# A change to a kernel

A Trainium2 kernel in raw Bass. Each change is traced through the code before it is run; then its result is given, and at the end why.

## The inputs

From the reference program:

~~~python
D_MODEL = 1024
BATCH = 1
SEQ = 256
DEPTH = 2
N_MEM = 256
ATT_GROUPS = ((128, 1), (512, 4), (2048, 16))
N_ATT_GROUPS = len(ATT_GROUPS)
ATT_HEADS = 4
ATT_HEAD_DIM = 128
ATT_WIDTH = ATT_HEADS * ATT_HEAD_DIM
Q_BLOCK = 128
HGRN_EXPAND = 128
HGRN_WIDTH = D_MODEL
HGRN_HEADS = HGRN_WIDTH // HGRN_EXPAND
HGRN_CHUNK = 64
D_FF = 2816
X_HEADS = 4
X_HEAD_DIM = D_MODEL // X_HEADS
ROPE_THETA = 10000.0
EPS = 1e-6
IN_SIZES = (N_ATT_GROUPS * ATT_WIDTH,) * 3 + (HGRN_WIDTH,) * 4 + (D_MODEL,) * 2
N_IN = sum(IN_SIZES)
HEAD_DIM = 64
D_MIX = D_MODEL
N_HEADS_A = 4
N_HEADS_B = 4
N_HEADS_C = D_MIX // HEAD_DIM - N_HEADS_A - N_HEADS_B
ROPE_DIM = HEAD_DIM // 4
ROPE_THETA_2 = 500000.0
MOBA_BLOCK = 256
MOBA_TOPK = 3
DSA_TOPK = 256
IDX_HEADS = 8
IDX_DIM = 64
N_MOD = 9
RMS_EPS = 1e-6
NEG = -1e30
D_IN = sum(SPLIT_SIZES)
_drawn_inputs = setup_inputs
def setup_inputs(seed=0):
    out = dict(first_inputs(seed))
    for name, value in second_inputs(seed + 1).items():
        if name != "x":
            out[name + "_2"] = value
    return out
def setup_inputs(seed=0):
    import zlib
    import numpy as np
    out = dict(_drawn_inputs(seed))
    spreads = {}
    factors = {'ffn1_norm': 3.086,
     'hgrn_head_norm': 4.608,
     'xattn_norm': 8.0,
     'mem_norm': 7.478,
     'ffn2_norm': 3.87,
     'qk_g_2': 8.0,
     'out_g_2': 4.01}
    for name, (base, spread) in spreads.items():
        noise = np.random.default_rng([zlib.crc32(name.encode()), seed]).standard_normal(out[name].shape)
        drawn = base * np.exp(spread * noise) if base else spread * noise
        out[name] = __import__('jax').numpy.asarray(drawn.astype(out[name].dtype))
    for name, factor in factors.items():
        out[name] = (out[name] * factor).astype(out[name].dtype)
    return out
~~~

## The kernel

This version passes the check below. Parts that the changes do not touch are left out, as marked.

~~~python
from contextlib import ExitStack
import numpy as np
import concourse.bass as bass
from concourse import mybir
F32 = mybir.dt.float32
F32R = mybir.dt.float32r
BF16 = mybir.dt.bfloat16
I32 = mybir.dt.int32
U8 = mybir.dt.uint8
ACT = mybir.ActivationFunctionType
ALU = mybir.AluOpType
AX = mybir.AxisListType
P = 128
T = 256
# ... lines 15 to 21 left out
NG = len(GROUPS)
HEADS = 4
# ... lines 24 to 29 left out
HIGHS = 3
# ... lines 31 to 34 left out
MIX = FFN_A + FFN_TILES
M_F, M_Q, M_I = MIX, MIX + 4, MIX + 8
M_QK, M_V = MIX + 12, MIX + 24
M_OG, M_GA, M_GB = MIX + 30, MIX + 34, MIX + 38
M_YB, M_YA = MIX + 42, MIX + 46
# ... lines 40 to 96 left out
def program(nc, x_t, mem_t, pos, stream, ada, vec, con, lmask, out):
    with ExitStack() as ctx:
# ... lines 99 to 111 left out
        val = sb("val", [P, 2, NG * HEADS * DH])
# ... lines 113 to 123 left out
        prob_t = sb("prob_t", [P, NG, 3 * P])
        def at(name, shape, offset, dt=F32):
# ... lines 126 to 133 left out
        o_hi = at("o_hi", [P, KD, T], hq_at, F32R)
        o_lo = at("o_lo", [P, KD, T], hi_at, F32R)
        att_hi = at("att_hi", [P, HEADS, T], hb_at, F32R)
        att_lo = at("att_lo", [P, HEADS, T], hb_at + HEADS * T * 4, F32R)
# ... lines 138 to 161 left out
        ps = ctx.enter_context(nc.psum_tensor("ps", [P, 8, 512], F32))
        def C(at, n):
            return con_sb[:, at:at + n]
        ident, ones = C(C_ID, P), C(C_ONE, P)
# ... lines 166 to 169 left out
        for name in (
            "dve_chain", "act_chain", "pool_chain", "w_hi_ready", "w_lo_ready", "merged_hi", "mem_hi_ready", "att_hi_ready", "o_hi_ready", "silu_done", "hidden_step", "prod_done", "x_ready", "sq_ready",
            "ss_ready", "var_ready", "rstd_ready", "h_ready", "evac_done", "forget_exp", "forget_ready", "log_ready",
            "cumsum_ready", "decay_arg", "decay_exp", "e_ready", "level_done", "level_used", "a_zeroed", "rot_done",
            "rot_scaled", "rope_done", "o_done", "o_sq", "o_copied", "o_ss", "o_var", "o_rstd", "o_ready", "scores_done",
            "scores_read", "max_ready", "exp_ready", "probs_ready", "pt_done", "pt_ready", "pv_done",
            "att_ready", "yb_used", "ya_used", "merged", "mem_ready", "store", "load", "vec_ready",
# ... lines 177 to 183 left out
        S = type("S", (), s)
# ... lines 185 to 191 left out
        def high(act, l, block, p):
# ... lines 193 to 197 left out
            nc.scalar.activation(w_hi[:, p % HIGHS, :], ring[:, p % RING, :], ACT.Copy).then_inc(S.w_hi_ready, 1)
        def low(dve, block, p):
            if p >= (TILES_1, TILES_2)[block - 1]:
                return
            dve.wait_ge(S.w_hi_ready, p + 1)
            nc.vector.tensor_tensor(ring_lo[:, p % RING, :], ring[:, p % RING, :],
                                    w_hi[:, p % HIGHS, :].bitcast(F32), ALU.subtract).then_inc(S.w_lo_ready, 1)
# ... lines 205 to 211 left out
        def both(pair, k, a=0, b=T):
            return pair[0][:, k, a:b], pair[1][:, k, a:b]
        def project(pe, p, bank, src, second=None):
            pe.wait_ge(S.w_lo_ready, p + 1)
            for n in range(2):
                for k in range(KD):
                    if second and n == 0 and k == KD // 2:
                        pe.wait_ge(*second)
                    mm = triple(ps[:, bank, n * T:(n + 1) * T], weights(p, k * T + n * P, k * T + (n + 1) * P),
                                both(src, k), k == 0, k == KD - 1)
            mm.then_inc(S.tile_done, 1)
# ... lines 223 to 374 left out
        def ffn_dve(dve, l, layers, block, p0, f):
# ... lines 376 to 386 left out
            low(dve, block, p0 + HIGHS)
            gated(0, 1)
            low(dve, block, p0 + HIGHS + 1)
            ada_product(dve, l, layers, PER_FFN * f, 0)
            for i in range(1, CHUNKS):
                t = 3 * i - 1
                low(dve, block, p0 + t + HIGHS)
                gated(i, t + 1)
                low(dve, block, p0 + t + HIGHS + 1)
                low(dve, block, p0 + t + HIGHS + 2)
                ada_product(dve, l, layers, PER_FFN * f, i)
            low(dve, block, p0 + FFN_TILES - 1 + HIGHS)
        def residual(dve, p_last, bank, scale, then=None):
# ... lines 400 to 437 left out
            def _(act):
                chain = Chain(act, S.act_chain)
                act.wait_ge(S.vec_ready, 1)
                act.wait_ge(S.decay_arg, 1)
                nc.scalar.preload_act_table_set("natural_log_exp_and_others")
                nc.scalar.activation(lb[:], lb[:], ACT.Exp).then_inc(S.decay_exp, 1)
                act.wait_ge(S.mem_loaded, 16)
                norm_act(act, chain, 0, 0, e_buf[0], mem)
                act.wait_ge(S.load, 32)
                nc.scalar.activation(silu_c[:], vec_sb[:, VEC_C:VEC_C + KD], ACT.Silu)
                act.wait_ge(S.rot_scaled, 1)
                nc.scalar.activation(sin1[:], sin1[:], ACT.Sin)
                nc.scalar.activation(cos1[:], cos1[:], ACT.Sin)
            @block.vector
            def _(dve):
                chain = Chain(dve, S.dve_chain)
                dve.wait_ge(S.load, 32)
                lbv = vec_sb[:, VEC_LB:VEC_LB + DEPTH * KD].rearrange("p (l k) -> p l k", l=DEPTH)
                top = small[:, 0:KD]
                chain(nc.vector.tensor_tensor(top, lbv[:, 0, :], lbv[:, 1, :], ALU.max))
                nc.vector.tensor_tensor(lb[:], lbv, top.unsqueeze(1).broadcast_to([P, DEPTH, KD]),
                                        ALU.subtract).then_inc(S.decay_arg, 1)
                ang, turn = rope_a[:, 0, :], rope_b[:, 0, :]
                chain(nc.vector.tensor_copy(ang, pos_i[:]))
                chain(nc.vector.tensor_scalar(ang, ang, vec_sb[:, VEC_INV:VEC_INV + 1], None, ALU.mult))
                whole = 1.5 * 2.0 ** 23
                c1 = 6.28125
                c2 = float(np.float32(np.round((TWO_PI - c1) * 2.0 ** 21) / 2.0 ** 21))
                c3 = TWO_PI - c1 - c2
                for table, quarter in ((sin1, 0.0), (cos1, 0.25)):
                    chain(nc.vector.tensor_scalar(turn, ang, 1 / TWO_PI, quarter, ALU.mult, ALU.add))
                    chain(nc.vector.tensor_scalar(turn, turn, whole, None, ALU.add))
                    chain(nc.vector.tensor_scalar(turn, turn, whole, None, ALU.subtract))
                    chain(nc.vector.scalar_tensor_tensor(out=table[:], in0=turn, scalar=-c1, in1=ang,
                                                         op0=ALU.mult, op1=ALU.add))
                    for c in (c2, c3):
                        chain(nc.vector.scalar_tensor_tensor(out=table[:], in0=turn, scalar=-c, in1=table[:],
                                                             op0=ALU.mult, op1=ALU.add))
                    chain(nc.vector.tensor_scalar(table[:], table[:], quarter * TWO_PI, None, ALU.add))
                    pi = float(np.nextafter(np.float32(np.pi), np.float32(0)))
                    chain(nc.vector.tensor_scalar(table[:], table[:], pi, -pi, ALU.min, ALU.max))
                nc.vector.memset(small[:, 15:16], 0.0).then_inc(S.rot_scaled, 1)
                rstd_dve(dve, chain, 0)
                nc.vector.tensor_tensor(mem[:], mem[:], rstd[:].unsqueeze(1).broadcast_to([P, KD, T]), ALU.mult)
                dve.wait_ge(S.decay_exp, 1)
                chain(nc.vector.tensor_tensor(top, lb[:, 0, :], lb[:, 1, :], ALU.add))
                chain(nc.vector.reciprocal(top, top))
                chain(nc.vector.tensor_tensor(lb[:], lb[:], top.unsqueeze(1).broadcast_to([P, DEPTH, KD]), ALU.mult))
                chain(nc.vector.tensor_tensor(lb[:, 1, :], lb[:, 0, :], lb[:, 1, :], ALU.add))
                chain(nc.vector.tensor_tensor(lb[:, 1, :], lb[:, 1, :], lb[:, 0, :], ALU.subtract))
                chain(nc.vector.tensor_tensor(lb[:, 0, :], lb[:, 0, :], lb[:, 0, :], ALU.subtract))
                dve.wait_ge(S.lm_loaded, 16)
                nc.vector.tensor_copy(lm[:].rearrange("p a b -> p (a b)"),
                                      e_buf[1][:].rearrange("p k t -> p (k t)")[:, 0:LEVELS * P])
        nc.all_engine_barrier(sems_to_clear=layer_sems)
        levels = [P >> i for i in range(LEVELS)]
        b_flat = hb[:].rearrange("p k t -> p (k t)")
        hq_flat = hq[:].rearrange("p k t -> p (k t)")
        hi_flat = hi[:].rearrange("p a v -> p (a v)")
# ... lines 497 to 502 stand in the diff
            ffn_pe(pe, FFN_A, 0, 0)
            pe.wait_ge(S.x_ready, 4)
            norm_pe(pe, 1, e_buf[0])
            pe.wait_ge(S.ada_done, PER_FFN)
            ada_pe(pe)
            pe.wait_ge(S.h_ready, 4)
            for n in range(12):
                if n >= 3:
                    pe.wait_ge(S.evac_done, n - 2)
                (project_tok if n >= 8 else project)(pe, MIX + n, n % 3, h2)
            def rotate(n):
                pe.wait_ge(S.evac_done, 12 + n + 1)
                if n == 0:
                    pe.wait_ge(S.mod_ready, 2)
                if n >= 1:
                    pe.wait_ge(S.rot_scaled, n)
                nc.tensor.matmul(ps[:, 3, :], C(C_R1, P), qk[:, 2 * n:2 * n + 2, :].rearrange("p k t -> p (k t)"),
                                 start=True, stop=True).then_inc(S.rot_done, 1)
            def level(i):
                if i < LEVELS:
                    pe.wait_ge(S.e_ready, i + 1)
                sta, mov = (e_buf[i % 2], e_buf[i % 2]) if i < LEVELS else (hk, hq)
                for g in range(2):
                    if i >= 1:
                        pe.wait_ge(S.level_used, 2 * (i - 1) + g + 1)
                    for hd in range(4 * g, 4 * g + 4):
                        j = hd % 4
                        if i == 0:
                            mm = nc.tensor.matmul(ps[:, 4 + 2 * g, j * P:(j + 1) * P], sta[:, hd, 0:P],
                                                  mov[:, hd, P:T], start=True, stop=True)
                            continue
                        for t in range(2):
                            at = (j % 2) * T + t * P
                            mm = nc.tensor.matmul(ps[:, 4 + 2 * g + j // 2, at:at + P],
                                                  sta[:, hd, t * P:(t + 1) * P], mov[:, hd, t * P:(t + 1) * P],
                                                  start=True, stop=True)
                    mm.then_inc(S.level_done, 1)
            for i in range(LEVELS + 1):
                for n in (2 * i, 2 * i + 1):
                    pe.wait_ge(S.evac_done, 12 + n - 2)
                    (project if n < 12 else project_tok)(pe, M_QK + n, (12 + n) % 3, h2)
                    if 1 <= n <= 12:
                        rotate(n - 1)
                if i == LEVELS:
                    pe.wait_ge(S.cumsum_ready, 1)
                level(i)
            def gate_tile(n):
                pe.wait_ge(S.evac_done, 30 + n - 1 if n >= 2 else 30)
                project(pe, M_OG + n, n % 2, h2)
            gate_tile(0)
            gate_tile(1)
            for hd in range(HG):
                if hd % 4 == 0:
                    pe.wait_ge(S.level_used, 2 * LEVELS + hd // 4 + 1)
                o = ps[:, 4 + hd // 2, (hd % 2) * T:(hd % 2 + 1) * T]
                v = slice(hd * P, (hd + 1) * P)
                nc.tensor.matmul(o, hi[:, 0, v], a_hg[:, hd, 0:2, :].rearrange("p a t -> p (a t)"),
                                 start=True, stop=False, skip_group_check=True)
                mm = nc.tensor.matmul(o[:, P:T], hi[:, 1, v], a_hg[:, hd, 2, :], start=False, stop=True,
                                      skip_group_check=True)
                if hd % 4 == 3:
                    mm.then_inc(S.o_done, 1)
            gate_tile(2)
            gate_tile(3)
            for b in range(4):
                if b % 2 == 0:
                    pe.wait_ge(S.o_copied, b // 2 + 1)
                mm = nc.tensor.matmul(ps[:, 4 + b, :], ones, hq[:, 2 * b:2 * b + 2, :].rearrange("p k t -> p (k t)"),
                                      start=True, stop=True)
            mm.then_inc(S.o_ss, 1)
            gate_tile(4)
# ... lines 574 to 583 stand in the diff
                    mm = nc.tensor.matmul(ps[:, 5 + g // 2, (g % 2) * T:(g % 2 + 1) * T], q[:, P:T], k,
                                          start=True, stop=True)
                mm.then_inc(S.scores_done, 1)
            def flip(hd):
# ... lines 588 to 603 stand in the diff
                                     skip_group_check=True)
                    mm = nc.tensor.matmul(o[:, P:T], val[:, 1, v], prob_t[:, g, T:T + P], start=False,
                                          stop=(g == NG - 1), skip_group_check=True)
                mm.then_inc(S.pv_done, 1)
            n = 5
            for hd in range(HEADS):
                scores(hd)
                gate_tile(n)
                n += 1
                if hd >= 1:
                    weigh(hd - 1)
                if hd < 3:
                    gate_tile(n)
# ... lines 617 to 627 stand in the diff
            pe.wait_ge(S.evac_done, 42)
            for j in range(2):
                p = M_YA + j
                pe.wait_ge(S.w_lo_ready, p + 1)
                for n in range(4):
                    for k in range(HEADS):
                        mm = triple(ps[:, 2 * j + n // 2, (n % 2) * T:(n % 2 + 1) * T],
                                    weights(p, k * 512 + n * P, k * 512 + (n + 1) * P),
                                    both((att_hi, att_lo), k), k == 0, k == HEADS - 1)
                mm.then_inc(S.tile_done, 1)
            pe.wait_ge(S.mem_ready, 1)
            for n in range(2):
                pe.wait_ge(S.yb_used, n + 1)
                project(pe, M_KV0 + n, 4 + n, (mem_hi, mem_lo))
            pe.wait_ge(S.merged, 2)
            for b in range(4):
                project(pe, M_OUT + b, b, h2)
            for n in range(2, 8):
                if n < 4:
                    pe.wait_ge(S.yb_used, n + 1)
                else:
                    pe.wait_ge(S.evac_done, 42 + n - 3)
                if n == 4:
                    pe.wait_ge(S.x_ready, 8)
                    norm_pe(pe, 2, e_buf[0])
                (project if n < 4 else project_tok)(pe, M_KV1 + n - 2, 4 + n % 4, (mem_hi, mem_lo))
            pe.wait_ge(S.h_ready, 6)
            pe.wait_ge(S.rstd_ready, 3)
            for b in range(4):
                project(pe, X_Q + b, b, h2)
            def x_scores(hd):
                pe.wait_ge(S.evac_done, 50 + hd + 1)
                if hd < 2:
                    pe.wait_ge(S.evac_done, 50)
                else:
                    pe.wait_ge(S.scores_read, 2 * HEADS + hd - 1)
                for t in range(2):
                    for k in range(2):
                        mm = nc.tensor.matmul(ps[:, 4 + hd % 2, t * T:(t + 1) * T],
                                              qk[:, 8 + 2 * hd + k, t * P:(t + 1) * P], qk[:, 2 * hd + k, :],
                                              start=(k == 0), stop=(k == 1))
                mm.then_inc(S.scores_done, 1)
            def x_flip(hd):
                pe.wait_ge(S.probs_ready, HEADS + hd + 1)
                if hd >= 2:
                    pe.wait_ge(S.pt_ready, HEADS + hd - 1)
                for kt in range(2):
                    for t in range(2):
                        mm = nc.tensor.transpose(ps[:, 6 + hd % 2, kt * T + t * P:kt * T + (t + 1) * P],
                                                 prob[hd % 2][:, t * T + kt * P:t * T + (kt + 1) * P], ident)
                mm.then_inc(S.pt_done, 1)
            def x_weigh(hd):
                pe.wait_ge(S.pt_ready, HEADS + hd + 1)
                pt = prob_t[:].rearrange("p a b -> p (a b)")
                for dt in range(2):
                    for kt in range(2):
                        c = hd * XHD + dt * P
                        mm = nc.tensor.matmul(ps[:, hd, dt * T:(dt + 1) * T], val[:, kt, c:c + P],
                                              pt[:, (hd % 2) * 512 + kt * T:(hd % 2) * 512 + (kt + 1) * T],
# ... lines 687 to 690 left out
            for hd in range(HEADS):
                x_flip(hd)
                if hd + 2 < HEADS:
                    x_scores(hd + 2)
                x_weigh(hd)
            pe.wait_ge(S.att_ready, 2 * HEADS)
            for b in range(4):
                project(pe, X_O + b, 4 + b, h2)
# ... lines 699 to 701 left out
        def one_act(act, l):
# ... lines 703 to 709 left out
            norm_act(act, chain, 1, 4, e_buf[0])
            def evac(p, out, bank, func=ACT.Copy, scale=1.0):
                act.wait_ge(S.tile_done, p + 1)
                src = ps[:, bank, :]
                if len(out.shape) == 3:
                    src = src.rearrange("p (a t) -> p a t", a=2)
                nc.scalar.activation(out, src, func, scale=scale).then_inc(S.evac_done, 1)
                high(act, l, 1, p + HIGHS)
            for n in range(4):
                evac(M_F + n, hk[:, 2 * n:2 * n + 2, :], n % 3, ACT.Exp, -1.0)
            for n in range(4):
                evac(M_Q + n, hq[:, 2 * n:2 * n + 2, :], (4 + n) % 3, ACT.Copy, P ** -0.5)
            evac(M_I, hi[:, :, 0:T], 8 % 3)
            nc.scalar.preload_act_table_set("natural_log_exp_and_others")
            act.wait_ge(S.forget_ready, 1)
            nc.scalar.activation(hb[:], hb[:], ACT.Ln).then_inc(S.log_ready, 1)
            for n in range(1, 4):
                evac(M_I + n, hi[:, :, n * T:(n + 1) * T], (8 + n) % 3)
            def decay(i):
                act.wait_ge(S.decay_arg, i + 1)
                nc.scalar.activation(e_buf[i % 2][:], e_buf[i % 2][:], ACT.Exp).then_inc(S.decay_exp, 1)
            for i in range(LEVELS + 1):
                if i < LEVELS:
                    decay(i)
                for n in (2 * i, 2 * i + 1):
                    dst = qk[:, 2 * n:2 * n + 2, :] if n < 12 else val[:, :, (n - 12) * T:(n - 11) * T]
                    evac(M_QK + n, dst, (12 + n) % 3)
            def gate(n):
                if n < 4:
                    if n == 0:
                        act.wait_ge(S.e_ready, LEVELS)
                    evac(M_OG + n, hb[:, 2 * n:2 * n + 2, :], n % 2, ACT.Silu)
                else:
                    buf = e_buf[0] if n >= 8 else e_buf[1]
                    if n == 4:
                        act.wait_ge(S.level_done, 2 * LEVELS)
                    evac(M_OG + n, buf[:, 2 * (n % 4):2 * (n % 4) + 2, :], n % 2, ACT.Tanh, 0.5)
            gate(0)
            gate(1)
            for g in range(2):
                act.wait_ge(S.o_done, g + 1)
                act.wait_ge(S.level_done, 2 * LEVELS + 2)
                part = ps[:, 4 + 2 * g:6 + 2 * g, :].rearrange("p b (a t) -> p (b a) t", a=2)
                nc.scalar.activation(hk[:, 4 * g:4 * g + 4, :], part, ACT.Copy)
                nc.scalar.activation(hq[:, 4 * g:4 * g + 4, :], part, ACT.Square).then_inc(S.o_copied, 1)
            gate(2)
            gate(3)
            nc.scalar.preload_act_table_set("natural_log_exp_and_others")
            act.wait_ge(S.o_var, 1)
            chain(nc.scalar.activation(hi_flat, hq_flat, ACT.Ln))
            nc.scalar.activation(hi_flat, hi_flat, ACT.Exp, scale=-0.5).then_inc(S.o_rstd, 1)
            gate(4)
            def exps(hd):
                act.wait_ge(S.max_ready, hd + 1)
                p = prob[hd % 2]
                nc.scalar.activation(p[:, 0:3 * P], p[:, 0:3 * P], ACT.Exp, bias=small[:, 0:1],
                                     accum_out=small[:, 2:3])
                nc.scalar.activation(p[:, 3 * P:], p[:, 3 * P:], ACT.Exp, bias=small[:, 1:2],
                                     accum_out=small[:, 3:4]).then_inc(S.exp_ready, 1)
            def flipped(hd):
# ... lines 770 to 780 stand in the diff
                gate(n)
                n += 1
                if hd >= 1:
                    weighed(hd - 1)
                if hd < 3:
                    gate(n)
                    n += 1
                flipped(hd)
            weighed(HEADS - 1)
            act.wait_ge(S.vec_ready, 1)
            for k in range(KD):
                ins = nc.scalar.activation(mem_hi[:, k, :], mem[:, k, :], ACT.Copy,
                                           scale=v_now[:, V1_MEM + k:V1_MEM + k + 1])
            ins.then_inc(S.mem_hi_ready, 1)
            for b in range(4):
                act.wait_ge(S.tile_done, M_YB + b + 1)
                high(act, l, 1, M_YB + b + HIGHS)
            for j in range(2):
                act.wait_ge(S.tile_done, M_YA + j + 1)
                high(act, l, 1, M_YA + j + HIGHS)
            for j in range(2):
                act.wait_ge(S.ya_used, 2 + j + 1)
                nc.scalar.activation(h_hi[:, 4 * j:4 * j + 4, :], e_buf[1][:, 4 * j:4 * j + 4, :],
                                     ACT.Copy).then_inc(S.merged_hi, 1)
            def kv_evac(n):
                p = M_KV0 + n if n < 2 else M_KV1 + n - 2
                dst = qk[:, 2 * n:2 * n + 2, :] if n < 4 else val[:, :, (n - 4) * T:(n - 3) * T]
                evac(p, dst, 4 + n % 4)
            kv_evac(0)
            kv_evac(1)
            for b in range(4):
                act.wait_ge(S.tile_done, M_OUT + b + 1)
                high(act, l, 1, M_OUT + b + HIGHS)
            def kv_early():
                for n in range(2, 4):
                    kv_evac(n)
            norm_act(act, chain, 2, 8, e_buf[0], between=kv_early)
            for n in range(4, 8):
                kv_evac(n)
            for n in range(4):
                evac(X_Q + n, qk[:, 8 + 2 * n:10 + 2 * n, :], n)
            def x_exps(hd):
                act.wait_ge(S.max_ready, HEADS + hd + 1)
                p = prob[hd % 2]
                for t in range(2):
                    ins = nc.scalar.activation(p[:, t * T:(t + 1) * T], p[:, t * T:(t + 1) * T], ACT.Exp,
                                               bias=small[:, 4 * (hd % 2) + t:4 * (hd % 2) + t + 1],
                                               accum_out=small[:, 4 * (hd % 2) + 2 + t:4 * (hd % 2) + 3 + t])
                ins.then_inc(S.exp_ready, 1)
            def x_flipped(hd):
                act.wait_ge(S.pt_done, HEADS + hd + 1)
                if hd >= 2:
                    act.wait_ge(S.pv_done, HEADS + hd - 1)
                pt = prob_t[:].rearrange("p a b -> p (a b)")
                nc.scalar.activation(pt[:, (hd % 2) * 512:(hd % 2 + 1) * 512], ps[:, 6 + hd % 2, :],
                                     ACT.Copy).then_inc(S.pt_ready, 1)
            def x_weighed(hd):
                act.wait_ge(S.pv_done, HEADS + hd + 1)
                nc.scalar.activation(h_hi[:, 2 * hd:2 * hd + 2, :],
                                     ps[:, hd, :].rearrange("p (a t) -> p a t", a=2),
                                     ACT.Copy).then_inc(S.att_hi_ready, 1)
            x_exps(0)
            for hd in range(HEADS):
                if hd + 1 < HEADS:
# ... lines 845 to 852 left out
        def one_dve(dve, l):
# ... lines 854 to 859 left out
            norm_dve(dve, chain, 0, 0, v_now[:, V1_FFN1:V1_FFN1 + KD],
                     between=lambda: low(dve, 1, FFN_A))
            for j in range(1, HIGHS):
                low(dve, 1, FFN_A + j)
# ... lines 864 to 868 left out
            for n in range(4):
                low(dve, 1, M_F + n + HIGHS)
            dve.wait_ge(S.evac_done, 4)
            chain(nc.vector.tensor_scalar(hk[:], hk[:], 1.0, None, ALU.add))
            for hd in range(HG):
                ins = nc.vector.reciprocal(hk[:, hd, :], hk[:, hd, :])
                if hd == 2:
                    low(dve, 1, M_Q + HIGHS)
                if hd == 5:
                    low(dve, 1, M_Q + 1 + HIGHS)
            chain(ins)
            low(dve, 1, M_Q + 2 + HIGHS)
# ... lines 881 to 885 left out
            low(dve, 1, M_Q + 3 + HIGHS)
# ... lines 887 to 890 left out
            low(dve, 1, M_I + HIGHS)
# ... lines 892 to 925 left out
                nc.vector.tensor_tensor(hi_, hi_, halves(hq, half)[1], ALU.mult).then_inc(S.e_ready, 1)
            def gather(i):
                if i == 0:
                    dve.wait_ge(S.a_zeroed, 1)
                for g in range(2):
                    dve.wait_ge(S.level_done, 2 * i + g + 1)
                    if i == 0:
                        ins = nc.vector.tensor_copy(a_hg[:, 4 * g:4 * g + 4, 1, :],
                                                    ps[:, 4 + 2 * g, :].rearrange("p (a t) -> p a t", a=4))
                    else:
                        src = ps[:, 4 + 2 * g:6 + 2 * g, :].rearrange("p b (a two t) -> p (b a) two t", a=2, two=2)
                        for t in range(2):
                            ins = nc.vector.copy_predicated(
                                a_hg[:, 4 * g:4 * g + 4, 2 * t, :],
                                lm[:, i - 1, :].unsqueeze(1).broadcast_to([P, 4, P]), src[:, :, t, :])
                    ins.then_inc(S.level_used, 1)
            def rot_scale(n):
                dve.wait_ge(S.rot_done, n + 1)
                if n >= 1:
                    dve.wait_ge(S.rope_done, n)
                nc.vector.tensor_tensor(rope_b[:], ps[:, 3, :].rearrange("p (a t) -> p a t", a=2),
                                        sin1[:].unsqueeze(1).broadcast_to([P, 2, T]),
                                        ALU.mult).then_inc(S.rot_scaled, 1)
            args(0)
            for n in range(1, 4):
                low(dve, 1, M_I + n + HIGHS)
            for i in range(LEVELS + 1):
                if i >= 1:
                    gather(i - 1)
                if 0 <= 2 * i - 2 < 12:
                    rot_scale(2 * i - 2)
                if i < LEVELS:
                    factors(i)
                if i + 1 < LEVELS:
                    args(i + 1)
                low(dve, 1, M_QK + 2 * i + HIGHS)
                if 0 <= 2 * i - 1 < 12:
                    rot_scale(2 * i - 1)
                low(dve, 1, M_QK + 2 * i + 1 + HIGHS)
            gather(LEVELS)
            for n in range(4):
                low(dve, 1, M_OG + n + HIGHS)
            hk_flat = hk[:].rearrange("p k t -> p (k t)")
            dve.wait_ge(S.o_ss, 1)
            nc.vector.tensor_scalar(hq_flat, ps[:, 4:8, :].rearrange("p b t -> p (b t)"), 1.0 / P, EPS,
                                    ALU.mult, ALU.add).then_inc(S.o_var, 1)
            low(dve, 1, M_OG + 4 + HIGHS)
            def o_gated():
                dve.wait_ge(S.evac_done, 34)
                for hd in range(HG):
                    ins = nc.vector.scalar_tensor_tensor(out=hk[:, hd, :], in0=hk[:, hd, :],
                                                         scalar=v_now[:, V1_HEAD + hd:V1_HEAD + hd + 1],
                                                         in1=hb[:, hd, :], op0=ALU.mult, op1=ALU.mult)
                chain(ins)
            def o_scaled():
                dve.wait_ge(S.o_rstd, 1)
                refine(chain, hi_flat, hq_flat)
                chain(nc.vector.tensor_tensor(hk_flat, hk_flat, hi_flat, ALU.mult))
            def o_split():
                chain(nc.vector.tensor_copy(o_hi[:], hk[:]))
# ... lines 986 to 992 stand in the diff
                dve.wait_ge(S.scores_done, count + 1)
                for src, lo, hi_ in parts:
                    if mask is None:
                        ins = nc.vector.tensor_scalar(p[:, lo:hi_], src, scale, None, ALU.mult)
                    else:
                        ins = nc.vector.scalar_tensor_tensor(out=p[:, lo:hi_], in0=src, scalar=scale,
                                                             in1=mask[:, lo:hi_], op0=ALU.mult, op1=ALU.add)
                    if mask is not None:
                        ins.then_inc(S.scores_read, 1)
                if mask is None:
                    ins.then_inc(S.scores_read, 1)
                    dve.wait_ge(S.scores_read, 2 * HEADS + hd + 1)
                    cuts = ((0, T), (T, 2 * T))
                else:
                    dve.wait_ge(S.scores_read, 2 * (hd + 1))
                    cuts = ((0, 3 * P), (3 * P, 9 * P))
                for t, (lo, hi_) in enumerate(cuts):
                    ins = nc.vector.tensor_reduce(small[:, at + t:at + t + 1], p[:, lo:hi_], AX.X, ALU.max,
                                                  negate=True)
                ins.then_inc(S.max_ready, 1)
            def normalise(hd, count, at, cuts):
                p = prob[hd % 2]
                dve.wait_ge(S.exp_ready, count + 1)
                chain(nc.vector.reciprocal(small[:, at + 2:at + 4], small[:, at + 2:at + 4]))
                for t, (lo, hi_) in enumerate(cuts):
                    ins = nc.vector.tensor_scalar(p[:, lo:hi_], p[:, lo:hi_], small[:, at + 2 + t:at + 3 + t],
                                                  None, ALU.mult)
                ins.then_inc(S.probs_ready, 1)
            for hd in range(HEADS):
                parts = ((ps[:, 4, 0:3 * P], 0, 3 * P),
                         (ps[:, 5:7, :].rearrange("p b t -> p (b t)")[:, 0:6 * P], 3 * P, 9 * P))
                if hd >= 2:
                    dve.wait_ge(S.pt_done, hd - 1)
                soften(hd, parts, hd, C(C_M1, 9 * P), DH ** -0.5, 0)
# ... lines 1027 to 1035 stand in the diff
            dve.wait_ge(S.mem_hi_ready, 1)
            for k in range(KD):
                ins = nc.vector.scalar_tensor_tensor(out=mem_lo[:, k, :], in0=mem[:, k, :],
                                                     scalar=v_now[:, V1_MEM + k:V1_MEM + k + 1],
                                                     in1=mem_hi[:, k, :].bitcast(F32), op0=ALU.mult, op1=ALU.subtract)
            ins.then_inc(S.mem_ready, 1)
            dve.wait_ge(S.evac_done, 42)
            for b in range(4):
                dve.wait_ge(S.tile_done, M_YB + b + 1)
                part = e_buf[0][:, 2 * b:2 * b + 2, :].rearrange("p k t -> p (k t)")
                nc.vector.scalar_tensor_tensor(out=part, in0=part, scalar=1.0, in1=ps[:, 4 + b, :],
                                               op0=ALU.add, op1=ALU.mult).then_inc(S.yb_used, 1)
                low(dve, 1, M_YB + b + HIGHS)
            dve.wait_ge(S.yb_used, 4)
            for j in range(2):
                dve.wait_ge(S.tile_done, M_YA + j + 1)
                part = e_buf[1][:, 4 * j:4 * j + 4, :].rearrange("p k t -> p (k t)")
                nc.vector.scalar_tensor_tensor(out=part, in0=part, scalar=1.0,
                                               in1=ps[:, 2 * j:2 * j + 2, :].rearrange("p b t -> p (b t)"),
                                               op0=ALU.add, op1=ALU.mult).then_inc(S.ya_used, 1)
                dve.wait_ge(S.ya_used, 2 * j + 1)
                nc.vector.tensor_tensor(part, part, e_buf[0][:, 4 * j:4 * j + 4, :].rearrange("p k t -> p (k t)"),
                                        ALU.add).then_inc(S.ya_used, 1)
                low(dve, 1, M_YA + j + HIGHS)
            for j in range(2):
                dve.wait_ge(S.merged_hi, j + 1)
                nc.vector.tensor_tensor(h_lo[:, 4 * j:4 * j + 4, :], e_buf[1][:, 4 * j:4 * j + 4, :],
                                        h_hi[:, 4 * j:4 * j + 4, :].bitcast(F32), ALU.subtract).then_inc(S.merged, 1)
            for n in range(2):
                low(dve, 1, M_KV0 + n + HIGHS)
            residual(dve, lambda b: M_OUT + b, 0, 0.5, lambda b: low(dve, 1, M_OUT + b + HIGHS))
            def kv_lows():
                low(dve, 1, M_KV1 + HIGHS)
                low(dve, 1, M_KV1 + 1 + HIGHS)
            norm_dve(dve, chain, 2, 8, v_now[:, V1_X:V1_X + KD], between=kv_lows)
            for n in range(2, 6):
                low(dve, 1, M_KV1 + n + HIGHS)
            for b in range(4):
                low(dve, 1, X_Q + b + HIGHS)
            x_cuts = ((0, T), (T, 2 * T))
            def x_soften(hd):
                if hd >= 2:
                    dve.wait_ge(S.pt_done, HEADS + hd - 1)
                soften(hd, ((ps[:, 4 + hd % 2, :], 0, 2 * T),), HEADS + hd, None, XHD ** -0.5, 4 * (hd % 2))
            def x_low(hd):
                dve.wait_ge(S.att_hi_ready, HEADS + hd + 1)
                nc.vector.tensor_tensor(h_lo[:, 2 * hd:2 * hd + 2, :], ps[:, hd, :].rearrange("p (a t) -> p a t", a=2),
                                        h_hi[:, 2 * hd:2 * hd + 2, :].bitcast(F32),
                                        ALU.subtract).then_inc(S.att_ready, 1)
            x_soften(0)
            for hd in range(HEADS):
                if hd == 0:
                    x_soften(1)
                normalise(hd, HEADS + hd, 4 * (hd % 2), x_cuts)
                if 1 <= hd < HEADS - 1:
                    x_soften(hd + 1)
                if hd >= 1:
                    x_low(hd - 1)
            x_low(HEADS - 1)
            residual(dve, lambda b: X_O + b, 4, 1.0, lambda b: low(dve, 1, X_O + b + HIGHS))
# ... lines 1096 to 1164 left out
        pt2 = prob_t
# ... lines 1166 to 1171 left out
        def two_pe(pe, l):
# ... lines 1173 to 1180 left out
            def tile(n):
# ... lines 1182 to 1193 left out
                else:
                    project(pe, p, n % 3, h2)
# ... lines 1196 to 1221 left out
            for t in range(2):
                mm = nc.tensor.transpose(ps[:, 2, T + t * P:T + (t + 1) * P], fq[:, 4, t * P:(t + 1) * P], ident)
# ... lines 1224 to 1260 left out
            def flip(n):
                pe.wait_ge(S.probs_ready, n + 1)
                if n >= 1:
                    pe.wait_ge(S.pt_ready, n)
                for c, at in enumerate((0, P, 2 * P)):
                    mm = nc.tensor.transpose(ps[:, 6, c * P:(c + 1) * P], prob_2[n % 2][:, at:at + P], ident)
# ... lines 1267 to 1287 left out
            def pair_sums(j):
                pe.wait_ge(S.o_sq, j + 1)
                if j >= 1:
                    pe.wait_ge(S.o_var, j)
# ... lines 1292 to 1296 left out
            for i in range(HEADS_2 + 3):
# ... lines 1298 to 1306 left out
                if 0 <= n < HEADS_2:
                    weigh(n, pt2[:, n % 2, :], n * HD, 0, S.pt_ready, S.pv_done)
# ... lines 1309 to 1311 left out
            pe.wait_ge(S.o_ready, HEADS_2 // 2)
            for b in range(4):
                project(pe, Z_O + b, b, h2)
# ... lines 1315 to 1317 left out
        def two_act(act, l):
# ... lines 1319 to 1326 left out
            def evac(n):
# ... lines 1328 to 1330 left out
                if n == 2:
                    nc.scalar.activation(fq[:, 4, :], ps[:, 2, 0:T], ACT.Copy).then_inc(S.evac_done, 1)
                elif n < 2:
                    nc.scalar.activation(fq[:, 2 * n:2 * n + 2, :], src, ACT.Copy).then_inc(S.evac_done, 1)
                elif n < 7:
# ... lines 1336 to 1340 left out
                    nc.scalar.activation(fq[:, at:at + 2, :], src, ACT.Copy).then_inc(S.evac_done, 1)
                elif n < 11:
                    nc.scalar.activation(val[:, :, (n - 7) * T:(n - 6) * T], src, ACT.Copy).then_inc(S.evac_done, 1)
                else:
                    at = 13 + 2 * (n - 11)
                    nc.scalar.activation(fq[:, at:at + 2, :], src, ACT.Copy).then_inc(S.evac_done, 1)
# ... lines 1347 to 1357 left out
            nc.scalar.activation(w_idx[:].rearrange("p (t n) -> p t n", t=2),
                                 ps[:, 2, T:2 * T].rearrange("p (t n) -> p t n", t=2)[:, :, HD:HD + IDX],
                                 ACT.Copy).then_inc(S.wi_ready, 1)
            act.wait_ge(S.rope_done, 3)
            nc.scalar.activation(fq[HD:P, 4, :], fq[0:HD, 4, :], ACT.Copy).then_inc(S.ki_ready, 1)
# ... lines 1363 to 1388 left out
            def flipped(n):
# ... lines 1390 to 1392 left out
                nc.scalar.activation(pt2[:, n % 2, :], ps[:, 6, 0:3 * P], ACT.Copy).then_inc(S.pt_ready, 1)
                act.wait_ge(S.arg_ready, n + 1)
                nc.scalar.activation(st[:, 6 + n % 2, :], st[:, 6 + n % 2, :], ACT.Exp).then_inc(S.a_ready, 1)
            def pair_out(j):
# ... lines 1397 to 1399 left out
                nc.scalar.activation(hk_pairs[:, j, :, :], src, ACT.Copy)
                nc.scalar.activation(e_buf[0][:, 2 * j:2 * j + 2, :], src, ACT.Square).then_inc(S.o_sq, 1)
            def pair_rstd(j):
                act.wait_ge(S.o_var, j + 1)
                r = e_buf[0][:, 2 * j:2 * j + 2, :]
                chain(nc.scalar.activation(r, e_buf[1][:, 2 * j:2 * j + 2, :], ACT.Ln))
                nc.scalar.activation(r, r, ACT.Exp, scale=-0.5).then_inc(S.o_rstd, 1)
# ... lines 1407 to 1422 left out
        def two_dve(dve, l):
# ... lines 1424 to 1438 left out
            norm_dve(dve, chain, 0, 0, parts[1], parts[0], between=lambda: low(dve, 2, FFN_C))
            for j in range(1, HIGHS):
                low(dve, 2, FFN_C + j)
# ... lines 1442 to 1473 left out
            low(dve, 2, Z_QI + HIGHS)
            for j in range(N_ROPE):
                if j < NORMED:
                    low(dve, 2, Z_QI + j + 1 + HIGHS)
                rope(j)
                if j >= NORMED:
                    low(dve, 2, Z_QI + j + 1 + HIGHS)
# ... lines 1481 to 1497 left out
            for r in range(TOPK // 8):
# ... lines 1499 to 1508 left out
                if r % 3 == 2:
                    low(dve, 2, Z_V + 1 + r // 3 + HIGHS)
# ... lines 1511 to 1513 left out
            for n in range(3, 8):
                low(dve, 2, Z_V + n + HIGHS)
# ... lines 1516 to 1552 left out
            def pair_var(j):
                dve.wait_ge(S.o_ss, j + 1)
                nc.vector.tensor_scalar(e_buf[1][:, 2 * j:2 * j + 2, :].rearrange("p k t -> p (k t)"), ps[:, 3, :],
                                        1.0 / HD, EPS, ALU.mult, ALU.add).then_inc(S.o_var, 1)
            def pair_scaled(j):
                dve.wait_ge(S.o_rstd, j + 1)
# ... lines 1559 to 1567 left out
                nc.vector.tensor_tensor(h_lo_pairs[:, j, :, :], hk_pairs[:, j, :, :],
                                        h_hi_pairs[:, j, :, :].bitcast(F32), ALU.subtract).then_inc(S.o_ready, 1)
# ... lines 1570 to 1582 left out
            residual(dve, lambda b: Z_O + b, 0, parts[5], lambda b: low(dve, 2, Z_O + b + HIGHS))
# ... lines 1584 to 1687 left out
def layer_one(a, l):
    w = a["w_in"][l]
    aw = NG * HEADS * DH
# ... lines 1691 to 1696 left out
    tiles += list(a["w_att_branch"][l].reshape(HEADS, P, 2, 512).transpose(2, 1, 0, 3).reshape(2, P, TILE))
# ... lines 1698 to 1708 left out
    part, at = {}, 0
# ... lines 1710 to 1763 left out
~~~

## The check

Each version is built for the chip and then run in the instruction-level simulator with its race detector on. The run must end, and the outputs must be finite and agree with the reference within bounds. A version can fail by a data race, a semaphore race, a deadlock, NaN or inf, wrong values, a read of memory that it has not written, or a refusal by the build. The simulator fills memory that was never written with NaN and refuses most reads of bytes that still belong to an earlier tile. The race detector takes semaphore waits and drains, with what follows from them, as order. Queue order serves between TensorE's matmuls and transposes, except in the row-tile case below; on another engine it does not order a compute instruction's write after an earlier compute instruction's read, whatever the distance. It also counts as data races, when nothing orders them, two engines on one PSUM bank and 32-partition quadrant, reads included; two matmuls from different row tiles of one tiling mode into one bank and quadrant; and two Pool instructions in which different Q7 cores both read or both write the same 16 partitions, the cores being counted from each operand's start partition. A wait on an engine's compute instruction covers its earlier compute instructions. Most reads of SBUF or PSUM bytes last written under another tensor's name are refused, padding included.

## Change 1, to the kernel above

~~~diff
--- before.py
+++ after.py
@@ -497,6 +497,8 @@
         def halves(buf, half):
             v = buf[:].rearrange("p k (g two c) -> p (k g) two c", two=2, c=half)
             return v[:, :, 0, :], v[:, :, 1, :]
+        def flipped_block(j):
+            return ps[:, 2 + j // 4, (j % 4) * P:(j % 4 + 1) * P] if j < 8 else ps[:, 7, T:T + P]
         def one_pe(pe, l):
             norm_pe(pe, 0, e_buf[0])
             ada_pe(pe)
@@ -574,10 +576,9 @@
             def scores(hd):
                 if hd == 0:
                     pe.wait_ge(S.rope_done, 12)
-                    pe.wait_ge(S.o_rstd, 1)
+                    pe.wait_ge(S.o_var, 1)
                 else:
                     pe.wait_ge(S.scores_read, 2 * hd)
-                    pe.wait_ge(S.pt_ready, hd)
                 for g in range(NG):
                     q, k = qk[:, g * HEADS + hd, :], qk[:, (NG + g) * HEADS + hd, :]
                     nc.tensor.matmul(ps[:, 4, g * P:(g + 1) * P], q[:, 0:P], k[:, 0:P], start=True, stop=True)
@@ -588,16 +589,17 @@
                 pe.wait_ge(S.probs_ready, hd + 1)
                 if hd >= 1:
                     pe.wait_ge(S.pt_ready, hd)
+                    pe.wait_ge(S.att_ready, hd)
                 p = prob[hd % 2]
                 for g in range(NG):
                     for c, at in enumerate((g * P, 3 * P + g * T, 3 * P + g * T + P)):
-                        mm = nc.tensor.transpose(ps[:, 2 + g, c * P:(c + 1) * P], p[:, at:at + P], ident)
+                        mm = nc.tensor.transpose(flipped_block(3 * g + c), p[:, at:at + P], ident)
                 mm.then_inc(S.pt_done, 1)
             def weigh(hd):
                 pe.wait_ge(S.pt_ready, hd + 1)
                 if hd >= 1:
                     pe.wait_ge(S.att_ready, hd)
-                o = ps[:, 7, (hd % 2) * T:(hd % 2 + 1) * T]
+                o = ps[:, 7, 0:T]
                 for g in range(NG):
                     v = slice((g * HEADS + hd) * DH, (g * HEADS + hd + 1) * DH)
                     nc.tensor.matmul(o, val[:, 0, v], prob_t[:, g, 0:T], start=(g == 0), stop=False,
@@ -617,11 +619,10 @@
                     n += 1
                 flip(hd)
             pe.wait_ge(S.scores_read, 2 * HEADS)
+            pe.wait_ge(S.o_ready, 1)
+            project(pe, M_YB, 4, (o_hi, o_lo))
             weigh(HEADS - 1)
-            pe.wait_ge(S.o_ready, 1)
-            for b in (0, 1, 2):
-                if b == 0:
-                    pe.wait_ge(S.pt_ready, HEADS)
+            for b in (1, 2):
                 project(pe, M_YB + b, 4 + b, (o_hi, o_lo))
             pe.wait_ge(S.att_ready, HEADS)
             project(pe, M_YB + 3, 7, (o_hi, o_lo))
@@ -770,11 +771,12 @@
                 act.wait_ge(S.pt_done, hd + 1)
                 if hd >= 1:
                     act.wait_ge(S.pv_done, hd)
-                nc.scalar.activation(prob_t[:], ps[:, 2:5, 0:3 * P], ACT.Copy).then_inc(S.pt_ready, 1)
+                pt = prob_t[:].rearrange("p a b -> p (a b)")
+                nc.scalar.activation(pt[:, 0:8 * P], ps[:, 2:4, :].rearrange("p b t -> p (b t)"), ACT.Copy)
+                nc.scalar.activation(pt[:, 8 * P:], flipped_block(8), ACT.Copy).then_inc(S.pt_ready, 1)
             def weighed(hd):
                 act.wait_ge(S.pv_done, hd + 1)
-                nc.scalar.activation(att_hi[:, hd, :], ps[:, 7, (hd % 2) * T:(hd % 2 + 1) * T],
-                                     ACT.Copy).then_inc(S.att_hi_ready, 1)
+                nc.scalar.activation(att_hi[:, hd, :], ps[:, 7, 0:T], ACT.Copy).then_inc(S.att_hi_ready, 1)
             n = 5
             for hd in range(HEADS):
                 exps(hd)
@@ -986,7 +988,7 @@
                 nc.vector.tensor_tensor(o_lo[:], hk[:], o_hi[:].bitcast(F32), ALU.subtract).then_inc(S.o_ready, 1)
             def att_low(hd):
                 dve.wait_ge(S.att_hi_ready, hd + 1)
-                nc.vector.tensor_tensor(att_lo[:, hd, :], ps[:, 7, (hd % 2) * T:(hd % 2 + 1) * T],
+                nc.vector.tensor_tensor(att_lo[:, hd, :], ps[:, 7, 0:T],
                                         att_hi[:, hd, :].bitcast(F32), ALU.subtract).then_inc(S.att_ready, 1)
             def soften(hd, parts, count, mask, scale, at):
                 p = prob[hd % 2]
@@ -1027,9 +1029,9 @@
                 if hd < 3:
                     (o_gated, o_scaled, o_split)[hd]()
                 normalise(hd, hd, 0, ((0, 3 * P), (3 * P, 9 * P)))
-                low(dve, 1, M_OG + 5 + 2 * hd + HIGHS)
                 if hd >= 1:
                     att_low(hd - 1)
+                low(dve, 1, M_OG + 5 + 2 * hd + HIGHS)
                 if hd < 3:
                     low(dve, 1, M_OG + 6 + 2 * hd + HIGHS)
             att_low(HEADS - 1)
~~~

### Trace

1. Hunks in order.
 - New helper `flipped_block(j)`: j 0..7 in PSUM banks 2 and 3, j 8 in bank 7 columns 256:384.
 - `scores`: head 0 waits `o_var` in place of `o_rstd`; later heads lose `pt_ready`.
 - `flip`: new wait on `att_ready`; output moves from banks 2,3,4 to the helper's blocks.
 - `weigh`: output fixed at bank 7 columns 0:256.
 - PE tail: `project(pe, M_YB, 4, ...)` moves ahead of `weigh(3)`; the `pt_ready` wait on `HEADS` goes.
 - `flipped`: two ACT copies, one increment. `weighed` and `att_low`: bank 7 columns 0:256.
 - DVE loop: `att_low(hd - 1)` moves ahead of one `low`.

2. Helper and shapes. Transpose j = 3g+c lands in bank 2+j//4 at column (j%4)*128. j=0 is bank 2 col 0, j=4 is bank 3 col 0, j=7 is bank 3 col 384, j=8 is bank 7 col 256. The first copy flattens banks 2 and 3 to 1024 columns, so block j sits at `pt` column 128j; the second fills 1024:1152. `weigh` reads `prob_t[:, g, 0:T]` and `prob_t[:, g, T:T + P]`, which flatten to 384g + 0..383, that is blocks 3g, 3g+1, 3g+2. All 1152 columns are written and the order matches. Each transpose is 128 fp32 columns inside one bank. ACT may read PSUM and write SBUF. The helper is defined beside `halves`, visible to `one_pe` and `one_act`, and collides with no printed name.

3. Does scores(0) overwrite something once `o_rstd` is dropped? It writes banks 4, 5, 6. Their last reader is the DVE `tensor_scalar` over `ps[:, 4:8, :]`, which increments `o_var`. The ACT Ln and Exp behind `o_rstd` touch `hq_flat` and `hi_flat` only. The earlier ACT reads of banks 4 to 7 precede `o_copied`, which PE waits for before the sums. `o_var` is therefore exactly the bank's release.

4. Earlier scores also let DVE write `prob[0]` earlier. Could `prob` share bytes with `hi` or `hq`, whose `at` lines are partly left out? `o_scaled` reads both at hd=1, after soften(0) and soften(1) have written both prob buffers, in the old order as well. Sharing them would already ruin the old values. `hk` is likewise used at hd=1 and hd=2. The lost order exposes no dead buffer that the printed lines name.

5. Scores of later heads lose `pt_ready`. It guarded bank 4, where old flips wrote block row g=2. Flips now touch 2, 3 and 7; scores touch 4, 5, 6. For hd=1, `scores_read` >= 2 means both of soften(0)'s PSUM reads ended; for hd=3, >= 6. ACT flipped(0) reading banks 2, 3, 7 beside scores(1) meets no common bank. DVE's small columns: exps(1) writes small[:, 2:4] only after `max_ready` 2, which follows normalise(0) in DVE order, and a wait covers earlier instructions of that engine.

6. Bank 7 now holds both the transposed block and the weighted sum. First trip: flip(0) writes columns 256:384; last readers were before `o_var`, awaited in scores(0). flipped(0) reads it, then `pt_ready` becomes 1. The increment sits on the second copy, and that covers the first on the same engine. weigh(0) waits `pt_ready` 1, so the ACT read is over before PE writes columns 0:256.

7. Middle trip, hd=1: weigh(0) finishes with `pv_done` 1; ACT weighed(0) reads bank 7, `att_hi_ready` 1; DVE att_low(0) reads it after that, `att_ready` 1. flip(1) waits `att_ready` 1, so its j=8 transpose comes after both reads. Could ACT flipped(1) meet DVE att_low(0) in bank 7? flipped(1) waits `pt_done` 2, which follows flip(1), which follows att_low(0). The last trip, flip(3) with `att_ready` 3, has the same chain. Any two engines on bank 7 are separated by a semaphore each time.

8. Does `start=True` of weigh(0) damage the j=8 block? By the Trainium skill's PSUM page, `first_mm` clears bits over the bank, not data, and here the block has already been copied. The reverse, a transpose into the bank clearing bits of an open sum, would matter only between the matmuls of one `weigh`; flips are issued outside them, so no partial sum is lost. The old alternating halves are no longer needed, since weigh(hd) waits `att_ready` hd for the previous sum's readers.

9. `prob_t` overwrite: flipped(1) waits `pv_done` 1, so weigh(0)'s reads have ended before either copy writes. The second copy has disjoint columns.

10. Deadlock through the new flip wait? flip(hd) needs att_low(hd-1), which DVE reaches after normalise(hd). That needs exps(hd), from scores(hd), already issued on PE. att_low also needs weighed(hd-1), after gate(5+2hd) on ACT and weigh(hd-1) on PE, both ahead of flip(hd). Weights: gate tiles 5+2hd and, for hd < 3, 6+2hd need low tiles up to M_OG+6+2hd. Before the loop `low` has reached M_OG+7; iteration hd adds M_OG+8+2hd and, for hd < 3, M_OG+9+2hd. At hd=1 tiles up to M_OG+9 exist and 8 is needed; at hd=3, 13 exist and 11 is needed. The moved `low` waits for the high copy issued at gate(5+2hd), which does not depend on it. No cycle forms.

11. Tail. M_YB is MIX+42, that is M_OG+12; its low tile comes at hd=2 (5+4+3=12). `o_ready` 1 comes from `o_split` at hd=2. Bank 4 is free by `scores_read` 8, and no flip writes there. So project(M_YB) can finish before weigh(3), whose `pt_ready` 4 and `att_ready` 3 come from ACT and DVE work not waiting on it. M_YB+1 and M_YB+2 have low tiles 13 (hd=2) and 14 (hd=3). `tile_done` still rises in tile order. Banks 5 and 6 are likewise released by `scores_read` 8; bank 7 for M_YB+3 waits `att_ready` 4.

12. Banks 2 and 3 afterwards: M_YA's matmuls overwrite them behind weigh(3)'s `pt_ready` 4 on PE, so flipped(3) is done. Before the loop, bank 2 was released by `evac_done` 30 and bank 3's rotation reads by `rope_done` 12.

13. `att_hi` lies on `hb`, which o_gated reads. weighed(0) writes it after `pv_done` 1, which goes back through flip(0) and `probs_ready` 1 to normalise(0), behind o_gated on DVE. That order survives the change.

14. Nothing found fails. The riskiest access is the j=8 transpose into bank 7, beside ACT and DVE reads of the weighted sum; `pe.wait_ge(S.att_ready, hd)` in `flip` closes it, with `pt_ready` closing the other direction in `weigh`. The forecast is a pass.

Verdict before the run: it passes the check (chance of passing: 90 in 100).

### Result

The version passed the check. It also gave the right result on a Trainium2 chip.

## Why change 1 passed

A near version failed with a data race:

~~~text
PsumBankConflict: PSUM bank conflict (core 0): PE WRITE(ps) and the earlier DVE READ(ps) both use PSUM bank 7, partitions 0-31, and nothing orders them: the earlier instruction is DVE instruction #416 and engine PE is only synchronized with DVE instructions through #414.
Prior Instruction I-9158 : DVE TensorTensor wait:S[att_hi_ready]>=1 out=[dt.float32r@att_lo_59_set:[[1024, 128], [1, 256]]] in=[dt.float32@ps_set+3584:[[4096, 128], [1, 256]], dt.float32@att_hi_58_set:[[1024, 128], [1, 256]]] op=AluOpType.subtract  update:S[att_ready]++1
[cut]
~~~

From that version to this one:

~~~diff
--- before.py
+++ after.py
@@ -590,4 +590,5 @@
                 if hd >= 1:
                     pe.wait_ge(S.pt_ready, hd)
+                    pe.wait_ge(S.att_ready, hd)
                 p = prob[hd % 2]
                 for g in range(NG):
@@ -1029,7 +1030,7 @@
                     (o_gated, o_scaled, o_split)[hd]()
                 normalise(hd, hd, 0, ((0, 3 * P), (3 * P, 9 * P)))
-                low(dve, 1, M_OG + 5 + 2 * hd + HIGHS)
                 if hd >= 1:
                     att_low(hd - 1)
+                low(dve, 1, M_OG + 5 + 2 * hd + HIGHS)
                 if hd < 3:
                     low(dve, 1, M_OG + 6 + 2 * hd + HIGHS)
~~~

The weakest place is PSUM bank 7, which now holds both the weighted sum in columns 0:256 and the ninth transposed block, `ps[:, 7, T:T + P]`. PE writes that block in `flip(hd)`, while DVE's `att_low(hd - 1)` may still be reading the sum from the same bank. The columns differ, but the check's rule counts two engines on one bank and quadrant. The PSUM page of the Trainium skill likewise says to guard by bank × quadrant, not by address.

In `flip`, `pe.wait_ge(S.att_ready, hd)` supplies the order: `att_low(hd - 1)` itself increments `att_ready`.

The near version lacks that line. Its message shows a DVE subtract that waits `att_hi_ready` >= 1 and reads `ps` at +3584, which is 7 × 512, so bank 7 column 0: `att_low(0)`, instruction #416. The PE instruction is not named; it is likely the j = 8 transpose of `flip(1)`. PE was ordered with DVE only through #414, likely the last instruction of `normalise(1)`, reached through `probs_ready`. `att_low(0)` comes after that, so `probs_ready` cannot cover it.

The opposite direction, PE writing the sum while ACT may still be reading the block from the same bank, is closed by `pe.wait_ge(S.pt_ready, hd + 1)` in `weigh`. The near version on a chip: not run.

The trace in hindsight. The forecast was right. Steps 6 and 7 decided it: they follow bank 7 through `pt_ready`, `pv_done`, `att_hi_ready` and `att_ready`, and step 14 names the very line whose absence failed in the near version. The recount agrees: nine blocks fill 1152 columns, lows reach M_OG+7 before the loop, and M_YB's low tile is 5 + 4 + 3 = 12. Step 4 rests partly on left-out `at` lines for where `prob` lies; its argument from the later read in `o_scaled` is sound, and the result agrees with it. The pass also settles step 10's deadlock question and step 11's tail order for the checker.

To carry over. When a repacking puts one stage's PE output into a PSUM bank that another engine still reads for an earlier stage, check that PE is ordered behind that read, by a wait on the reader's own increment or on one that follows from it, even if the columns are disjoint; an increment made earlier on the reader's queue does not cover it.
